# A change to a kernel

A Trainium2 kernel in Tile. Each change is traced through the code before it is run; then its result is given, and at the end why.

## The inputs

From the reference program:

~~~python
D_MODEL = 1024
BATCH = 1
SEQ = 512
DEPTH = 2
N_MIXERS = 2
MLA_HEADS = 8
MLA_Q_LORA = 256
MLA_KV_LORA = 256
MLA_NOPE = 128
MLA_ROPE = 64
MLA_V = 128
ROPE_THETA = 10000.0
Q_BLOCK = 128
HGRN_HEADS = 8
HGRN_DK = D_MODEL // HGRN_HEADS
HGRN_DV = D_MODEL // HGRN_HEADS
HGRN_CHUNK = 64
D_FF = ((8 * D_MODEL // 3 + 255) // 256) * 256
D_PLE = 256
LN_EPS = 1e-5
RMS_EPS = 1e-6
DEEPNORM_ALPHA = (2 * DEPTH) ** 0.25
DEEPNORM_BETA = (8 * DEPTH) ** -0.25
N_MLA_LAYERS = (DEPTH + N_MIXERS - 1) // N_MIXERS
N_HGRN_LAYERS = DEPTH // N_MIXERS
kernel_name = 'hybrid_mla_hgrn2_deepnorm_ple'
_drawn_inputs = setup_inputs
def setup_inputs(seed: int = 0) -> dict:
    key = jax.random.key(seed)
    ks = jax.random.split(key, 24)
    def w(k, shape, fan_in, scale=1.0):
        return jax.random.normal(k, shape, jnp.float32) * (fan_in ** -0.5) * scale
    def gain(k, shape):
        return 1.0 + 0.05 * jax.random.normal(k, shape, jnp.float32)
    def bias(k, shape):
        return 0.02 * jax.random.normal(k, shape, jnp.float32)
    NM, NH = N_MLA_LAYERS, N_HGRN_LAYERS
    return {
        'x': jax.random.normal(ks[0], (BATCH, SEQ, D_MODEL), jnp.float32),
        'p': jax.random.normal(ks[1], (DEPTH, BATCH, SEQ, D_PLE), jnp.float32),
        'positions': jnp.tile(jnp.arange(SEQ, dtype=jnp.int32)[None, :], (BATCH, 1)),
        'mla_w_dqkv': w(ks[2], (NM, D_MODEL, MLA_Q_LORA + MLA_KV_LORA + MLA_ROPE), D_MODEL),
        'mla_q_norm': gain(ks[3], (NM, MLA_Q_LORA)),
        'mla_kv_norm': gain(ks[4], (NM, MLA_KV_LORA)),
        'mla_w_uq': w(ks[5], (NM, MLA_Q_LORA, MLA_HEADS * (MLA_NOPE + MLA_ROPE)), MLA_Q_LORA),
        'mla_w_ukv': w(ks[6], (NM, MLA_KV_LORA, MLA_HEADS * (MLA_NOPE + MLA_V)), MLA_KV_LORA),
        'mla_w_o': w(ks[7], (NM, MLA_HEADS * MLA_V, D_MODEL), MLA_HEADS * MLA_V, DEEPNORM_BETA),
        'hgrn_w_in': w(ks[8], (NH, D_MODEL, 2 * HGRN_HEADS * HGRN_DK + 2 * HGRN_HEADS * HGRN_DV), D_MODEL),
        'hgrn_lb_logits': 0.1 * jax.random.normal(ks[9], (DEPTH, HGRN_HEADS * HGRN_DK), jnp.float32),
        'hgrn_out_norm': gain(ks[10], (NH, HGRN_HEADS * HGRN_DV)),
        'hgrn_w_o': w(ks[11], (NH, HGRN_HEADS * HGRN_DV, D_MODEL), HGRN_HEADS * HGRN_DV, DEEPNORM_BETA),
        'ffn_w_in': w(ks[12], (DEPTH, D_MODEL, 2 * D_FF), D_MODEL),
        'ffn_w_down': w(ks[13], (DEPTH, D_FF, D_MODEL), D_FF, DEEPNORM_BETA),
        'ln_mix_g': gain(ks[14], (DEPTH, D_MODEL)),
        'ln_mix_b': bias(ks[15], (DEPTH, D_MODEL)),
        'ln_ffn_g': gain(ks[16], (DEPTH, D_MODEL)),
        'ln_ffn_b': bias(ks[17], (DEPTH, D_MODEL)),
        'ple_w_proj': w(ks[18], (DEPTH, D_PLE, D_MODEL), D_PLE),
        'ple_w_gate': w(ks[19], (DEPTH, D_MODEL, D_MODEL), D_MODEL),
    }
def setup_inputs(seed=0):
    import zlib
    import numpy as np
    out = dict(_drawn_inputs(seed))
    spreads = {}
    factors = {'mla_q_norm': 8.0, 'mla_kv_norm': 8.0, 'hgrn_lb_logits': 8.0, 'hgrn_out_norm': 6.011}
    for name, (base, spread) in spreads.items():
        noise = np.random.default_rng([zlib.crc32(name.encode()), seed]).standard_normal(out[name].shape)
        drawn = base * np.exp(spread * noise) if base else spread * noise
        out[name] = __import__('jax').numpy.asarray(drawn.astype(out[name].dtype))
    for name, factor in factors.items():
        out[name] = (out[name] * factor).astype(out[name].dtype)
    return out
~~~

## The kernel

This version passes the check below. Parts that the changes do not touch are left out, as marked.

~~~python
import math
from contextlib import ExitStack
import numpy as np
import concourse.bacc as bacc
import concourse.bass as bass
import concourse.tile as tile
from concourse import mybir
from concourse._compat import with_exitstack
from concourse.bass_utils import run_bass_kernel_spmd
from concourse.masks import make_identity
F32 = mybir.dt.float32
F32R = mybir.dt.float32r
# ... lines 13 to 18 left out
P = 128
S = 512
D = 1024
NT = S // P
KC = D // P
DEPTH = 2
H = 8
NOPE = 128
ROPE = 64
HALF = ROPE // 2
DFF = 2816
NF = DFF // P
LN_EPS = 1e-5
RMS_EPS = 1e-6
ALPHA = (2 * DEPTH) ** 0.25
SM_SCALE = (NOPE + ROPE) ** -0.5
# ... lines 35 to 41 stand in the diff
    getcontext().prec = 60
    pi = Decimal("3.14159265358979323846264338327950288419716939937510582097494")
    t = (Decimal(2) ** e) / (2 * pi)
    t -= t.to_integral_value(rounding="ROUND_HALF_EVEN")
    out = []
    for bits in (12, 24, 36):
        w = (t * 2 ** bits).to_integral_value(rounding="ROUND_HALF_EVEN") / Decimal(2) ** bits
        out.append(float(w))
        t -= w
    return out
# ... lines 52 to 63 stand in the diff
        self.ps = pool("ps", bufs=4, space=bass.MemoryType.PSUM)
        self.n = 0
        self.pend = []
    def nm(self, s):
        self.n += 1
# ... lines 69 to 76 stand in the diff
        return self.sm.tile(shape, dt, tag=tag, bufs=bufs, name=self.nm(tag))
    def split(self, hi, lo, src, eng=None):
        self.nc.scalar.activation(hi, src, AF.Copy)
        (eng or self.nc.vector).tensor_tensor(out=lo, in0=src, in1=hi.bitcast(F32), op=ALU.subtract)
    def unit(self, src, pool=False):
        raw = self.wp.tile([P, 1024], F32, tag="raw", bufs=3, name=self.nm("raw"))
        self.nc.sync.dma_start(raw, src)
        hi = self.wp.tile([P, 1024], F32R, tag="whi", bufs=5, name=self.nm("whi"))
# ... lines 85 to 95 stand in the diff
        nc.vector.tensor_scalar(out=v, in0=src, scalar1=mul, scalar2=eps, op0=ALU.mult, op1=ALU.add)
        r = self.small([P, n], tag="rr")
        nc.gpsimd.tensor_tensor(out=r, in0=v, in1=self.mhalf[:, :n], op=ALU.pow)
        return r
    def consts(self):
        nc, cst = self.nc, self.cst
        warm = self.small([P, 1], tag="warm", bufs=1)
        nc.vector.memset(warm, 0.0)
        nc.scalar.activation(warm, warm, AF.Sin)
        self.mhalf = cst.tile([P, 8], F32, name="mhalf")
        nc.vector.memset(self.mhalf, -0.5)
        self.ident = cst.tile([P, P], F32, name="ident")
        make_identity(nc, self.ident)
        self.identb = cst.tile([P, P], BF16, name="identb")
        nc.vector.tensor_copy(self.identb, self.ident)
        self.cmask = cst.tile([P, P], BF16, name="cmask")
# ... lines 112 to 114 left out
        self.cmask_r = cst.tile([P, P], BF16, name="cmask_r")
# ... lines 116 to 118 left out
        self.lmask = cst.tile([P, NLEV, 2, P // 2], U8, name="lmask")
        self.lb = cst.tile([P, H], F32, name="lb")
# ... lines 121 to 131 left out
    def rope_tables(self, pos, invf):
        v = self.nc.vector
        W = [P, NT, HALF]
        cs = self.mid([P, 2, NT, HALF], tag="mb")
# ... lines 136 to 141 left out
        first = True
        for e in (20, 8, -4):
# ... lines 144 to 150 left out
            if first:
                v.tensor_copy(acc, prod)
            else:
                v.tensor_tensor(out=acc, in0=acc, in1=prod, op=ALU.add)
            first = False
            for w in c[1:]:
                v.scalar_tensor_tensor(out=acc, in0=pc, scalar=w, in1=acc, op0=ALU.mult, op1=ALU.add)
        v.scalar_tensor_tensor(out=acc, in0=rem, scalar=1.0 / (2 * math.pi), in1=acc, op0=ALU.mult, op1=ALU.add)
        lim = 0.49999997
        for dst, shift in ((self.cos, 0.25), (self.sin, 0.0)):
            v.tensor_scalar(out=prod, in0=acc, scalar1=shift, scalar2=None, op0=ALU.add)
            v.tensor_scalar(out=frac, in0=prod, scalar1=1.5 * 2.0 ** 23, scalar2=1.5 * 2.0 ** 23, op0=ALU.add, op1=ALU.subtract)
            v.tensor_tensor(out=prod, in0=prod, in1=frac, op=ALU.subtract)
            v.tensor_scalar(out=prod, in0=prod, scalar1=lim, scalar2=-lim, op0=ALU.min, op1=ALU.max)
            self.nc.scalar.activation(dst, prod, AF.Sin, scale=2 * math.pi)
    def lower_bounds(self, lg):
        v = self.nc.vector
        t = lambda tag: self.small([P, H], tag=tag, bufs=1)
        mx, e, s = t("lb_m"), self.small([P, DEPTH, H], tag="lb_e", bufs=1), t("lb_s")
        v.tensor_tensor(out=mx, in0=lg[:, 0], in1=lg[:, 1], op=ALU.max)
        v.tensor_tensor(out=e, in0=lg, in1=mx[:, None, :].broadcast_to([P, DEPTH, H]), op=ALU.subtract)
        self.nc.scalar.activation(e, e, AF.Exp)
        v.tensor_tensor(out=s, in0=e[:, 0], in1=e[:, 1], op=ALU.add)
        v.reciprocal(s, s)
        v.tensor_tensor(out=e, in0=e, in1=s[:, None, :].broadcast_to([P, DEPTH, H]), op=ALU.mult)
# ... lines 176 to 189 stand in the diff
        for args in self.pend:
# ... lines 191 to 221 stand in the diff
        for t in range(NT):
            n = 256 if t in cut else 512
            for c in range(0, 512, n):
                ps = self.bank()[:, :n]
# ... lines 226 to 274 stand in the diff
                self.mm3(acc[t][n], [z[:, t * P:(t + 1) * P] for z in h],
                         [z[:, n * 512:(n + 1) * 512] for z in w], k == 0, k == NF - 1)
        for k in range(NF - NL):
            w, h = self.unit(self.i["ffn_w_down"][l, k]), hsplit(k)
            for t in range(NT):
                part(k, t, h, w)
        last = [(k, self.unit(self.i["ffn_w_down"][l, k]), hsplit(k)) for k in range(NF - NL, NF)]
        for t in range(NT):
            for k, w, h in last:
                part(k, t, h, w)
            self.flush()
# ... lines 286 to 292 stand in the diff
        praw = self.mid([P, 2, S])
# ... lines 294 to 321 stand in the diff
        v = self.nc.vector
        tmp = self.mid([P, 4, int(np.prod(shape[1:]))])
        a, b, c, d = (tmp[:, k] for k in range(4))
        r = lambda z: z.rearrange("p (a b) -> p a b", b=HALF)
        v.tensor_tensor(out=r(a), in0=t1, in1=cos, op=ALU.mult)
        v.tensor_tensor(out=r(b), in0=t2, in1=sin, op=ALU.mult)
        v.tensor_tensor(out=r(c), in0=t2, in1=cos, op=ALU.mult)
        v.tensor_tensor(out=r(d), in0=t1, in1=sin, op=ALU.mult)
        self.nc.gpsimd.tensor_tensor(out=dst[:, :, 0, 0:HALF], in0=r(a), in1=r(b), op=ALU.subtract)
        self.nc.gpsimd.tensor_tensor(out=dst[:, :, 0, HALF:ROPE], in0=r(c), in1=r(d), op=ALU.add)
        self.nc.scalar.activation(dst[:, :, 1, :], dst[:, :, 0, :], AF.Copy)
    def mla(self):
# ... lines 334 to 353 stand in the diff
            if kc < KC - NL:
                for t in range(NT):
                    down(kc, t, w)
            if kc == 2:
# ... lines 358 to 371 stand in the diff
                nc.scalar.activation(junk[:, :256], dq[t][n][:, :256], AF.Square, accum_out=ss[:, n:n + 1])
            r = self.rstd(ss, 1.0 / 256, RMS_EPS, 2)
            cn = self.small([P, 512], tag="t2", bufs=T2)
            for n in range(2):
                sl = slice(n * 256, (n + 1) * 256)
                nc.vector.scalar_tensor_tensor(out=cn[:, sl], in0=dq[t][n][:, :256], scalar=r[:, n:n + 1], in1=gn[:, sl],
                                               op0=ALU.mult, op1=ALU.mult)
                nc.vector.tensor_copy(kr[:, t, n * HALF:(n + 1) * HALF], dq[t][n][:, 256:288])
# ... lines 380 to 387 stand in the diff
            ps = self.bank()
            for k in range(2):
                self.mm3(ps, [z[:, k, t * P:(t + 1) * P] for z in cq], [z[:, k * 512:(k + 1) * 512] for z in wr], k == 0, k == 1)
            qd = self.mid([P, H, 2, ROPE])
            pv = ps.rearrange("p (h r) -> p h r", r=ROPE)
            cb_ = self.cos[:, t][:, None, :].broadcast_to([P, H, HALF])
            sb_ = self.sin[:, t][:, None, :].broadcast_to([P, H, HALF])
            self.rotate(qd, pv[:, :, :HALF], pv[:, :, HALF:], cb_, sb_, [P, H, HALF])
            return qd
        def rope_qT(t, qd):
            for g in range(2):
                qp = self.bank("tp")
# ... lines 400 to 406 stand in the diff
            for n in range(2):
                ps = self.bank()
# ... lines 409 to 424 stand in the diff
                rope_qT(t - 1, qd[t - 1])
        kps = self.bank("tp")
# ... lines 427 to 433 stand in the diff
            if h % 2 == 0 and q == 0:
                wqk[h // 2] = [z.rearrange("p (h q k f) -> p h q k f", h=2, q=2, k=2) for z in self.unit(i["mla_w_qk"][h // 2])]
            ps = self.bank()
            for k in range(2):
                self.mm3(ps, [z[:, h % 2, q, k] for z in wqk[h // 2]], [z[:, k] for z in (cq, ckv)[q]], k == 0, k == 1)
            tt = self.mid([P, 2, S], F32R)
            self.split(tt[:, 0], tt[:, 1], ps)
            nope[h, q] = (tt[:, 0], tt[:, 1])
        def softmax(h, t):
            nk = (t + 1) * P
# ... lines 444 to 451 stand in the diff
            nc.vector.tensor_scalar(out=mx[:, 1:2], in0=mx[:, 0:1], scalar1=-SM_SCALE, scalar2=None, op0=ALU.mult)
            ex = self.small([P, 512], tag="t2", bufs=T2)
            nc.scalar.activation(ex[:, :nk], ps[:, :nk], AF.Exp, bias=mx[:, 1:2], scale=SM_SCALE, accum_out=mx[:, 2:3])
            nc.vector.reciprocal(mx[:, 3:4], mx[:, 2:3])
            nc.vector.tensor_scalar(out=ex[:, :nk], in0=ex[:, :nk], scalar1=mx[:, 3:4], scalar2=None, op0=ALU.mult)
            return ex
        def turn(h, t, ex):
            if t == 0:
                wa = [self.mid([P, NT, 2, P], F32R, 'mb') for _ in range(2)]
                wb = self.mid([P, 2, 2, 2, P], F32R, 'mb')
                wTs[h] = [wa, (wb[:, 0], wb[:, 1])]
            tp = self.bank("tp")
            for j in range(t + 1):
                nc.tensor.transpose(out=tp[:, j * P:(j + 1) * P], in_=ex[:, j * P:(j + 1) * P], identity=self.ident)
            for j in range(0, t + 1, 2):
                m = min(2, t + 1 - j)
                dst = [z[:, t - j, :m] for z in wTs[h][j // 2]]
                self.split(dst[0], dst[1], tp[:, j * P:(j + m) * P].rearrange("p (a b) -> p a b", b=P))
# ... lines 470 to 478 stand in the diff
        project(0, 1)
        rope_qT(NT - 1, qd[NT - 1])
        exs = {}
        for n in range(H * NT + LAG + 1):
            if n < H * NT:
                h, t = divmod(n, NT)
                exs[n] = softmax(h, t)
                if h + 1 < H and t < 2:
# ... lines 487 to 491 left out
            if 0 <= m < H * NT:
                turn(m // NT, m % NT, exs.pop(m))
        return oT
    def hgrn(self, xT):
# ... lines 496 to 512 stand in the diff
            f = z[:, :W2].rearrange("p (b x w) -> p b x w", x=2, w=w)
            r = z[:, W2:].rearrange("p (b x w) -> p b x w", x=2, w=w)
# ... lines 515 to 522 stand in the diff
                h = 2 * p + hh
                hd = lambda z: z.rearrange("p (r c t) -> p c r t", r=2, t=P)[:, 2 * hh:2 * hh + 2]
                tok = lambda z: z.rearrange("p (c r t) -> p c r t", r=2, t=P)
                pf = []
                for q in range(2):
# ... lines 528 to 534 stand in the diff
                a_.activation(hd(F), pf[0], AF.Sigmoid)
                a_.activation(hd(K), pf[0], AF.Sigmoid, scale=-1.0)
                a_.activation(tok(sg), pf[1], AF.Sigmoid)
                v_.tensor_scalar(out=hd(F), in0=hd(F), scalar1=oml, scalar2=lb, op0=ALU.mult, op1=ALU.add)
                v_.tensor_scalar(out=hd(K), in0=hd(K), scalar1=oml, scalar2=None, op0=ALU.mult)
                v_.tensor_tensor(out=hd(A), in0=pf[1], in1=tok(sg), op=ALU.mult)
                v_.tensor_tensor(out=hd(Q), in0=hd(A), in1=hd(F), op=ALU.mult)
            for r in range(2):
                hd = slice(r * W2, (r + 1) * W2)
                ps = self.bank("sc")
                for t in range(NT):
                    ts = slice(r * W2 + t * P, r * W2 + (t + 1) * P)
                    nc.tensor.matmul(ps[:, t * P:(t + 1) * P], K[:, ts], A[:, ts], start=True, stop=True)
                v_.tensor_tensor(out=A[:, hd].rearrange("p (t s) -> p t s", s=P), in0=ps.rearrange("p (t s) -> p t s", s=P),
                                 in1=self.ident[:, None, :].broadcast_to([P, NT, P]), op=ALU.mult)
            fl = self.mid([P, 2 * S], tag="mb")
            o = 0
            for lev in range(NLEV):
                w = 1 << lev
                nb = S // w
                X = self.small([P, 512], tag="t2", bufs=T2)
                a_.activation(pair_view(*(X.rearrange("p (b x w) -> p b x w", x=2, w=w)[:, :, x, :] for x in range(2))),
                              both(K, w, 0), AF.Copy)
                ps = self.bank("sc")
                for c in range(4):
                    cs = [z[:, c * P:(c + 1) * P].rearrange("p (b x w) -> p b x w", x=2, w=w) for z in (Q[:, :W2], Q[:, W2:])]
                    nc.tensor.matmul(ps[:, c * P:(c + 1) * P], X[:, c * P:(c + 1) * P],
                                     pair_view(cs[0][:, :, 1, :], cs[1][:, :, 0, :]), start=True, stop=True)
                F2 = [z.rearrange("p (b x) -> p b x", x=2) for z in (F[:, :nb], F[:, nb:2 * nb])]
                bc = [P, nb // 2, w]
                fac = [pair_view(F2[0][:, :, x:x + 1].broadcast_to(bc), F2[1][:, :, 1 - x:2 - x].broadcast_to(bc)) for x in range(2)]
                qv, kv = both(Q, w, 1), both(K, w, 0)
                v_.tensor_tensor(out=kv, in0=kv, in1=fac[1], op=ALU.mult)
                v_.tensor_tensor(out=qv, in0=qv, in1=fac[0], op=ALU.mult)
                v_.copy_predicated(out=both(A, w, 1), mask=self.lmask[:, lev][:, :, None, :].broadcast_to([P, 2, 4, 64]),
# ... lines 570 to 572 left out
                Fv = F[:, :2 * nb].rearrange("p (b x) -> p b x", x=2)
                nc.gpsimd.tensor_tensor(out=Fn, in0=Fv[:, :, 0], in1=Fv[:, :, 1], op=ALU.mult)
                F = Fn
            for hh in range(2):
                h = 2 * p + hh
                hs = slice(h * P, (h + 1) * P)
                tile_of = lambda z, t: z[:, col(hh, t):col(hh, t) + P]
                kp = self.bank("tp")
                for t in range(NT - 1):
                    nc.tensor.transpose(out=kp[:, t * P:(t + 1) * P], in_=tile_of(K, t), identity=self.ident)
                ks = self.mid([P, 2, NT - 1, P], tag="mb")
                kT, Sx = ks[:, 0], ks[:, 1]
# ... lines 585 to 591 stand in the diff
                    v_.scalar_tensor_tensor(out=Sx[:, t], in0=Sx[:, t - 1], scalar=F[:, c:c + 1],
                                            in1=up[:, t * P:(t + 1) * P], op0=ALU.mult, op1=ALU.add)
# ... lines 594 to 600 stand in the diff
                junk = self.small([P, D], BF16, tag="t2", bufs=T2)
                for t in range(NT):
# ... lines 603 to 630 stand in the diff
                wo = self.i["hgrn_w_o"]
            xT = self.out_proj(oT, wo, x, 2 * l)
            xT = self.ffn(l, x, xT, 2 * l + 1)
            xT = self.ple(l, x, xT, l == DEPTH - 1)
# ... lines 635 to 637 left out
def token_order():
    t = np.arange(S).reshape(NT, P)
    t[1::2] = t[1::2, ::-1]
    return t.reshape(-1)
def layouts(x, p, positions, mla_w_dqkv, mla_q_norm, mla_kv_norm, mla_w_uq, mla_w_ukv, mla_w_o,
            hgrn_w_in, hgrn_lb_logits, hgrn_out_norm, hgrn_w_o, ffn_w_in, ffn_w_down,
# ... lines 644 to 649 left out
    o["x"] = c(x.reshape(NT, P, D).transpose(1, 0, 2))
    o["xT"] = c(x.T.reshape(KC, P, S).transpose(1, 0, 2))
    o["p"] = c(p.transpose(0, 2, 1).reshape(DEPTH, 2, P, S).transpose(0, 2, 1, 3))
    o["positions"] = c(positions.reshape(NT, P).T)
    o["inv_freq"] = c(np.broadcast_to((10000.0 ** (-np.arange(0, ROPE, 2) / ROPE)).astype(np.float32), (P, HALF)))
    o["lb_logits"] = c(a(hgrn_lb_logits).reshape(DEPTH, H, P).transpose(2, 0, 1))
    o["mla_norm"] = c(np.broadcast_to(np.concatenate([a(mla_q_norm)[0], a(mla_kv_norm)[0]]), (P, 512)))
    o["hgrn_out_norm"] = c(np.broadcast_to(a(hgrn_out_norm)[0], (P, D)))
    ln = []
# ... lines 659 to 663 left out
    for lev in range(NLEV):
        w = 1 << lev
        t = np.arange(P).reshape(-1, 2, w)
        lo, up = t[:, 0].reshape(1, -1), t[:, 1].reshape(1, -1)
# ... lines 668 to 671 left out
    o["mla_w_dqkv"] = c(np.concatenate([w[:, :256], w[:, 512:544], w[:, 256:512], w[:, 544:]], 1).reshape(KC, P, 576))
    uq = a(mla_w_uq)[0].reshape(2, P, H, NOPE + ROPE)
    ukv = a(mla_w_ukv)[0].reshape(2, P, H, 2, NOPE)
    qk = np.stack([uq[..., :NOPE], ukv[:, :, :, 0]])
    o["mla_w_qk"] = c(qk.reshape(2, 2, P, H // 2, 2, P).transpose(3, 2, 4, 0, 1, 5).reshape(H // 2, P, 1024))
    o["mla_w_qr"] = c(uq[..., NOPE:].transpose(1, 0, 2, 3).reshape(P, 1024))
    def halves(w):
        n = w.shape[0] // 256
        return w.reshape(n, 2, P, 2, 512).transpose(3, 0, 2, 1, 4).reshape(2, n, P, 1024)
    def blocks(w):
        n = w.shape[1] // P
        return w.reshape(KC, P, n, P).transpose(2, 1, 0, 3).reshape(n, P, 1024)
    o["mla_w_v"] = c(halves(ukv[:, :, :, 1].reshape(256, D))[:, 0])
    o["mla_w_o"] = c(halves(a(mla_w_o)[0]))
    w = a(hgrn_w_in)[0]
    o["hgrn_w_fq"] = c(np.stack([blocks(w[:, D:2 * D]), blocks(w[:, :D])], 1))
    o["hgrn_w_v"] = c(halves(w[:, 2 * D:3 * D]))
    o["hgrn_w_g"] = c(halves(w[:, 3 * D:]))
    o["hgrn_w_o"] = c(halves(a(hgrn_w_o)[0]))
    w = a(ffn_w_in)
    o["ffn_w_in"] = c(np.stack([np.stack([blocks(w[l][:, :DFF]), blocks(w[l][:, DFF:])], 1) for l in range(DEPTH)]))
    o["ffn_w_down"] = c(a(ffn_w_down).reshape(DEPTH, NF, P, D))
    o["ple_w_proj"] = c(np.stack([halves(a(ple_w_proj)[l])[:, 0] for l in range(DEPTH)]))
# ... lines 695 to 701 stand in the diff
    with tile.TileContext(nc) as tc:
        trunk(tc, ins, out)
    r = run_bass_kernel_spmd(nc, [arrays], core_ids=[0])
    y = r.results[0]["out"].transpose(1, 0, 2).reshape(S, D)
    return np.ascontiguousarray(y[np.argsort(token_order())])[None]
~~~

## The check

Each version is built for the chip and then run in the instruction-level simulator with its race detector on. The run must end, and the outputs must be finite and agree with the reference within bounds. A version can fail by a data race, a semaphore race, a deadlock, NaN or inf, wrong values, a read of memory that it has not written, or a refusal by the build. The simulator fills memory that was never written with NaN and refuses most reads of bytes that still belong to an earlier tile. Tile gives a tile its slot at its first write; tiles of one tag take their slots in the order in which the code first writes them, while other ready work may be reordered; a deadlock over slots is found when the kernel is built.

## Change 1, to the kernel above

~~~diff
--- before.py
+++ after.py
@@ -35,7 +35,8 @@
 NLEV = 7
 NEG = -1e30
 T2 = 4
-MID_BUFS = {"ma": 4, "mb": 5}
+MID_BUFS = {"ma": 5, "mb": 5}
+SLOTS = 14
 PSUM_BUFS = {"ps": 3, "sc": 2, "tp": 2, "wg": 1}
 def _turn_words(e):
     from decimal import Decimal, getcontext
@@ -52,12 +53,62 @@
 def pair_view(u, v):
     assert u.ap == v.ap
     return bass.AP(u.tensor, u.offset, [u.ap[0], (v.offset - u.offset, 2), *u.ap[1:]])
+class Rows:
+    def __init__(self, b, dt=F32):
+        self.z = [b.slot([P, 2, D], dt) for _ in range(NT // 2)]
+    def __call__(self, t, cols=slice(None)):
+        return self.z[t // 2][:, t % 2, cols]
+class Pair:
+    def __init__(self, b):
+        self.b = b
+        self.z = [[b.slot([P, 4, S], F32R) for _ in range(2)] for _ in range(KC // 4)]
+    def __call__(self, kc, cols=slice(None)):
+        return [z[:, kc % 4, cols] for z in self.z[kc // 4]]
+    def sink(self, t, n, ps):
+        hi, lo = (z[:, :, t * P:(t + 1) * P] for z in self.z[n])
+        self.b.split(hi, lo, ps)
+class Winograd:
+    def __init__(self, b):
+        self.b = b
+        two = lambda: [b.slot([P, 2, 4, 256], F32R) for _ in range(2)]
+        self.a1, self.s13, self.s24 = two(), two(), two()
+        self.a22 = b.slot([P, 2, 4, 256], F32R)
+        self.raw = [b.mid([P, 4, 256]) for _ in range(2)]
+        self.at = {}
+    def __call__(self, name):
+        if name == "A22":
+            return self.a22[:, 0], self.a22[:, 1]
+        z, n = {"A11": (self.a1, 0), "A12": (self.a1, 1), "S1": (self.s13, 0), "S3": (self.s13, 1),
+                "S2": (self.s24, 0), "S4": (self.s24, 1)}[name]
+        return z[0][:, n], z[1][:, n]
+    def sink(self, t, n, ps):
+        b, nc = self.b, self.b.nc
+        cs = slice(t % 2 * P, t % 2 * P + P)
+        if t < 2:
+            b.split(self.a1[0][:, n, :, cs], self.a1[1][:, n, :, cs], ps)
+            nc.scalar.activation(self.raw[n][:, :, cs], ps, AF.Copy)
+            return
+        if n == 0:
+            a21 = b.small([P, 4, P], tag="t2", bufs=T2)
+            nc.scalar.activation(a21, ps, AF.Copy)
+            sx = b.mid([P, 2, 4, P], tag="mb")
+            nc.vector.tensor_tensor(out=sx[:, 1], in0=self.raw[0][:, :, cs], in1=ps, op=ALU.subtract)
+            self.at[t] = a21, sx
+            return
+        a21, sx = self.at.pop(t)
+        sy = b.mid([P, 2, 4, P], tag="mb")
+        nc.vector.tensor_tensor(out=sx[:, 0], in0=ps, in1=a21, op=ALU.add)
+        nc.vector.tensor_tensor(out=sy[:, 0], in0=ps, in1=sx[:, 1], op=ALU.subtract)
+        b.split(self.a22[:, 0, :, cs], self.a22[:, 1, :, cs], ps)
+        nc.gpsimd.tensor_tensor(out=sy[:, 1], in0=self.raw[1][:, :, cs], in1=sy[:, 0], op=ALU.subtract)
+        b.split(self.s13[0][:, :, :, cs], self.s13[1][:, :, :, cs], sx)
+        b.split(self.s24[0][:, :, :, cs], self.s24[1][:, :, :, cs], sy)
 class Builder:
     def __init__(self, ctx, tc, ins, out):
         self.tc, self.nc, self.i, self.out = tc, tc.nc, ins, out
         pool = lambda name, **kw: ctx.enter_context(tc.tile_pool(name=name, **kw))
         self.cst = pool("cst", bufs=1)
-        self.big = pool("big", bufs=6)
+        self.big = pool("big", bufs=SLOTS)
         self.wp = pool("wp", bufs=5)
         self.t4 = pool("t4", bufs=4)
         self.sm = pool("sm", bufs=4)
@@ -69,8 +120,8 @@
         return f"{s}_{self.n}"
     def bank(self, tag="ps"):
         return self.ps.tile([P, 512], F32, tag=tag, bufs=PSUM_BUFS[tag], name=self.nm(tag))
-    def bigt(self, shape, dt=F32):
-        return self.big.tile(shape, dt, tag="big", name=self.nm("big"))
+    def slot(self, shape, dt=F32):
+        return self.big.tile(shape, dt, tag="big", bufs=SLOTS, name=self.nm("big"))
     def mid(self, shape, dt=F32, tag="ma"):
         return self.t4.tile(shape, dt, tag=tag, bufs=MID_BUFS[tag], name=self.nm(tag))
     def small(self, shape, dt=F32, tag="sm", bufs=4):
@@ -85,11 +136,11 @@
         lo = self.wp.tile([P, 1024], F32R, tag="wlo", bufs=5, name=self.nm("wlo"))
         self.split(hi, lo, raw, self.nc.gpsimd if pool else None)
         return hi, lo
-    def mm3(self, ps, a, b, start, stop):
+    def mm3(self, ps, a, b, start, stop, more=False):
         mm = self.nc.tensor.matmul
-        mm(ps, a[0], b[0], start=start, stop=False)
-        mm(ps, a[0], b[1], start=False, stop=False)
-        mm(ps, a[1], b[0], start=False, stop=stop)
+        mm(ps, a[0], b[0], start=start, stop=False, skip_group_check=more)
+        mm(ps, a[0], b[1], start=False, stop=False, skip_group_check=more)
+        mm(ps, a[1], b[0], start=False, stop=stop, skip_group_check=more)
     def rstd(self, src, mul, eps, n):
         nc = self.nc
         v = self.small([P, n], tag="rv")
@@ -176,14 +227,11 @@
         v.tensor_tensor(out=s, in0=e[:, 0], in1=e[:, 1], op=ALU.add)
         v.tensor_tensor(out=self.lb, in0=s, in1=e[:, 0], op=ALU.subtract)
         v.tensor_scalar(out=self.oml, in0=self.lb, scalar1=-1.0, scalar2=1.0, op0=ALU.mult, op1=ALU.add)
-    def to_feat(self, src, dst, t, c0, n):
-        for g in range(0, n, 4):
-            m = min(4, n - g)
-            ps = self.bank("tp")
-            for c in range(m):
-                self.nc.tensor.transpose(out=ps[:, c * P:(c + 1) * P], in_=src[:, (g + c) * P:(g + c + 1) * P], identity=self.ident)
-            sl = (slice(None), slice(c0 + g, c0 + g + m), slice(t * P, (t + 1) * P))
-            self.split(dst[0][sl], dst[1][sl], ps.rearrange("p (c t) -> p c t", t=P)[:, :m])
+    def to_feat(self, src, sink, t, n):
+        ps = self.bank("tp")
+        for c in range(4):
+            self.nc.tensor.transpose(out=ps[:, c * P:(c + 1) * P], in_=src[:, c * P:(c + 1) * P], identity=self.ident)
+        sink(t, n, ps.rearrange("p (c t) -> p c t", t=P))
     def defer(self, *args):
         self.pend.append(args)
     def flush(self):
@@ -191,31 +239,30 @@
             self.to_feat(*args)
         self.pend = []
     def ln_params(self, idx):
-        g = self.cst.tile([P, D], F32, tag="ln_g", bufs=1, name=self.nm("lng"))
-        b = self.cst.tile([P, D], F32, tag="ln_b", bufs=1, name=self.nm("lnb"))
-        self.nc.sync.dma_start(g, self.i["ln"][2 * idx])
-        self.nc.sync.dma_start(b, self.i["ln"][2 * idx + 1])
-        return g, b
+        gb = self.slot([P, 2, D])
+        for n in range(2):
+            self.nc.sync.dma_start(gb[:, n], self.i["ln"][2 * idx + n])
+        return gb[:, 0], gb[:, 1]
     def ln_half(self, x, t, n, ps, st):
-        xs = x[:, t, n * 512:(n + 1) * 512]
+        xs = x(t, slice(n * 512, (n + 1) * 512))
         self.nc.vector.scalar_tensor_tensor(out=xs, in0=xs, scalar=ALPHA, in1=ps, op0=ALU.mult, op1=ALU.add,
                                             accum_out=st[:, n:n + 1])
-    def ln_finish(self, x, t, st, gb, xT):
+    def ln_finish(self, x, t, st, gb, sink):
         nc, v = self.nc, self.nc.vector
         junk = self.small([P, D], BF16, tag="t2", bufs=T2)
         v.tensor_tensor(out=st[:, 2:3], in0=st[:, 0:1], in1=st[:, 1:2], op=ALU.add)
         v.tensor_scalar(out=st[:, 2:3], in0=st[:, 2:3], scalar1=-1.0 / D, scalar2=None, op0=ALU.mult)
-        nc.scalar.activation(junk, x[:, t], AF.Square, bias=st[:, 2:3], accum_out=st[:, 3:4])
+        nc.scalar.activation(junk, x(t), AF.Square, bias=st[:, 2:3], accum_out=st[:, 3:4])
         r = self.rstd(st[:, 3:4], 1.0 / D, LN_EPS, 1)
         for n in range(2):
             sl = slice(n * 512, (n + 1) * 512)
-            xs = x[:, t, sl]
+            xs = x(t, sl)
             v.scalar_tensor_tensor(out=xs, in0=xs, scalar=st[:, 2:3], in1=gb[0][:, sl], op0=ALU.add, op1=ALU.mult)
         for n in range(2):
             sl = slice(n * 512, (n + 1) * 512)
-            xs = x[:, t, sl]
+            xs = x(t, sl)
             v.scalar_tensor_tensor(out=xs, in0=xs, scalar=r, in1=gb[1][:, sl], op0=ALU.mult, op1=ALU.add)
-            self.defer(xs, xT, t, 4 * n, 4)
+            self.defer(xs, sink, t, n)
     def new_stats(self):
         return self.small([P, 4], tag="lnst", bufs=6)
     def rows(self, lhs, units, consume, cut=()):
@@ -226,49 +273,117 @@
                 for u, w in enumerate(units):
                     for k in range(2):
                         kc = 2 * u + k
-                        a = [z[:, kc, t * P:(t + 1) * P] for z in lhs]
+                        a = lhs(kc, slice(t * P, (t + 1) * P))
                         b = [z[:, k * 512 + c:k * 512 + c + n] for z in w]
                         self.mm3(ps, a, b, kc == 0, kc == KC - 1)
                 self.flush()
                 consume(t, slice(c, c + n), ps)
     def out_proj(self, lhs, src, x, ln):
-        xT = self.pair()
+        xT = Winograd(self)
         gb = self.ln_params(ln)
         st = [self.new_stats() for _ in range(NT)]
         self.rows(lhs, [self.unit(src[0, u]) for u in range(4)], lambda t, c, ps: self.ln_half(x, t, 0, ps, st[t]))
         def fin(t, c, ps):
             self.ln_half(x, t, 1, ps, st[t])
-            self.ln_finish(x, t, st[t], gb, xT)
+            self.ln_finish(x, t, st[t], gb, xT.sink)
         self.rows(lhs, [self.unit(src[1, u], u % 2 == 0) for u in range(4)], fin)
         return xT
+    def gate_up(self, l, xT):
+        nc, v = self.nc, self.nc.vector
+        win = self.i["ffn_w_in"][l]
+        hT = []
+        N = 256
+        def prep(j):
+            ra, rb = (self.wp.tile([P, 1024], F32, tag="raw", bufs=3, name=self.nm("raw")) for _ in range(2))
+            nc.sync.dma_start(ra, win[j, 0])
+            nc.sync.dma_start(rb, win[j, 1])
+            wt = lambda tag: self.wp.tile([P, 1024], F32R, tag=tag, bufs=5, name=self.nm(tag))
+            h1, l1 = wt("whi"), wt("wlo")
+            self.split(h1, l1, ra)
+            ta, tb = self.mid([P, 1024]), self.mid([P, 1024])
+            lo, up = slice(0, 512), slice(512, 1024)
+            nc.gpsimd.tensor_tensor(out=ta[:, up], in0=rb[:, up], in1=rb[:, lo], op=ALU.subtract)
+            nc.gpsimd.tensor_tensor(out=ta[:, lo], in0=rb[:, lo], in1=ra[:, lo], op=ALU.subtract)
+            v.tensor_tensor(out=tb[:, lo], in0=ta[:, up], in1=ra[:, lo], op=ALU.add)
+            v.tensor_tensor(out=tb[:, up], in0=tb[:, lo], in1=ra[:, up], op=ALU.subtract)
+            b22 = self.mid([P, 2, 512], F32R)
+            self.split(b22[:, 0], b22[:, 1], rb[:, up])
+            h2, l2 = wt("whi"), wt("wlo")
+            self.split(h2, l2, ta)
+            h3, l3 = self.mid([P, 1024], F32R, "mb"), self.mid([P, 1024], F32R, "mb")
+            self.split(h3, l3, tb)
+            return {"B11": (h1[:, lo], l1[:, lo]), "B21": (h1[:, up], l1[:, up]), "B22": (b22[:, 0], b22[:, 1]),
+                    "T1": (h2[:, lo], l2[:, lo]), "T3": (h2[:, up], l2[:, up]),
+                    "T2": (h3[:, lo], l3[:, lo]), "T4": (h3[:, up], l3[:, up])}
+        def product(ps, s, t, more=False):
+            for kc in range(4):
+                self.mm3(ps[:, :N], [z[:, kc * P:(kc + 1) * P] for z in t], [z[:, kc] for z in s],
+                         kc == 0 and not more, kc == 3, more)
+        def block(j):
+            w = prep(j)
+            if j < 20 and j % 4 == 0:
+                hT.append(self.slot([P, 4, S]))
+            elif j == 20:
+                hT.append(self.mid([P, 2, S]))
+            h = hT[j // 4][:, j % 4]
+            part = lambda: self.small([P, N], tag="part", bufs=7)
+            copy = lambda dst, src: nc.scalar.activation(dst, src[:, :N], AF.Copy)
+            A, B = self.bank(), self.bank("sc")
+            g0 = part()
+            product(A, xT("A11"), w["B11"])
+            copy(g0, A)
+            def p2():
+                product(B, xT("A12"), w["B21"])
+                v.tensor_tensor(out=g0, in0=B[:, :N], in1=g0, op=ALU.add)
+                nc.scalar.activation(g0, g0, AF.Silu)
+            def p4():
+                d = self.bank("wg")
+                product(d, xT("A22"), w["T4"])
+                g1 = part()
+                copy(g1, d)
+                return g1
+            if j < 2:
+                p2()
+                self.flush()
+                yield
+                g1 = p4()
+                yield
+            C = self.bank()
+            u0, u1 = part(), part()
+            product(C, xT("S1"), w["T1"])
+            copy(u1, C)
+            if j >= 2:
+                p2()
+            product(A, xT("S2"), w["T2"], True)
+            copy(u0, A)
+            if j >= 2:
+                g1 = p4()
+            product(C, xT("S4"), w["B22"], True)
+            v.tensor_tensor(out=u0, in0=C[:, :N], in1=u0, op=ALU.add)
+            nc.gpsimd.tensor_tensor(out=h[:, :N], in0=u0, in1=g0, op=ALU.mult)
+            product(A, xT("S3"), w["T3"], True)
+            v.tensor_tensor(out=g1, in0=A[:, :N], in1=g1, op=ALU.subtract)
+            v.tensor_tensor(out=u1, in0=A[:, :N], in1=u1, op=ALU.add)
+            nc.scalar.activation(g1, g1, AF.Silu)
+            nc.gpsimd.tensor_tensor(out=h[:, N:], in0=u1, in1=g1, op=ALU.mult)
+            yield
+        first = [block(0), block(1)]
+        for _ in range(3):
+            for b in first:
+                next(b)
+        for j in range(2, NF):
+            for _ in block(j):
+                pass
+        return hT
     def ffn(self, l, x, xT, ln):
-        nc = self.nc
-        hT = [self.bigt([P, 8, S]), self.bigt([P, 8, S]), self.bigt([P, 6, S])]
-        NB = 2
-        def block(j, w, lo, n):
-            ps = [self.bank(), self.bank()]
-            for q in range(2):
-                for kc in range(KC):
-                    self.mm3(ps[q][:, :n], [z[:, kc * P:(kc + 1) * P] for z in w[q]],
-                             [z[:, kc, lo:lo + n] for z in xT], kc == 0, kc == KC - 1)
-            g = self.small([P, 512], tag="t2", bufs=T2)
-            nc.scalar.activation(g[:, :n], ps[0][:, :n], AF.Silu)
-            nc.vector.tensor_tensor(out=hT[j // 8][:, j % 8, lo:lo + n], in0=ps[1][:, :n], in1=g[:, :n], op=ALU.mult)
-        win = self.i["ffn_w_in"][l]
-        ws = [[self.unit(win[j, q], True) for q in range(2)] for j in range(NB)]
-        for lo in (0, 256):
-            for j in range(NB):
-                block(j, ws[j], lo, 256)
-                self.flush()
-        for j in range(NB, NF):
-            block(j, [self.unit(win[j, q]) for q in range(2)], 0, 512)
+        hT = self.gate_up(l, xT)
         gb = self.ln_params(ln)
-        yT = self.pair()
+        yT = Pair(self)
         acc = [(self.bank(f), self.bank(g)) for f, g in (("tp", "tp"), ("sc", "sc"), ("ps", "ps"), ("ps", "wg"))]
         NL = 3
         def hsplit(k):
             h = self.mid([P, 2, S], F32R)
-            self.split(h[:, 0], h[:, 1], hT[k // 8][:, k % 8, :])
+            self.split(h[:, 0], h[:, 1], hT[k // 4][:, k % 4, :])
             return h[:, 0], h[:, 1]
         def part(k, t, h, w):
             for n in range(2):
@@ -286,7 +401,7 @@
             st = self.new_stats()
             for n in range(2):
                 self.ln_half(x, t, n, acc[t][n], st)
-            self.ln_finish(x, t, st, gb, yT)
+            self.ln_finish(x, t, st, gb, yT.sink)
         return yT
     def ple(self, l, x, xT, last):
         nc = self.nc
@@ -294,28 +409,28 @@
         nc.sync.dma_start(praw, self.i["p"][l])
         pT = (self.mid([P, 2, S], F32R), self.mid([P, 2, S], F32R))
         self.split(pT[0], pT[1], praw)
-        pp = self.bigt([P, NT, D])
-        yT = None if last else self.pair()
+        pp = Rows(self)
+        yT = None if last else Pair(self)
         for n in range(2):
             w = self.unit(self.i["ple_w_proj"][l, n])
             for t in range(NT):
                 ps = self.bank()
                 for k in range(2):
                     self.mm3(ps, [z[:, k, t * P:(t + 1) * P] for z in pT], [z[:, k * 512:(k + 1) * 512] for z in w], k == 0, k == 1)
-                nc.scalar.activation(pp[:, t, n * 512:(n + 1) * 512], ps, AF.Copy)
+                nc.scalar.activation(pp(t, slice(n * 512, (n + 1) * 512)), ps, AF.Copy)
         self.flush()
         for n in range(2):
             def fin(t, c, ps):
                 sg = self.small([P, 512], tag="t2", bufs=T2)[:, c]
                 c = slice(n * 512 + c.start, n * 512 + c.stop)
                 nc.scalar.activation(sg, ps, AF.Sigmoid)
-                xs = x[:, t, c]
-                nc.vector.tensor_tensor(out=sg, in0=sg, in1=pp[:, t, c], op=ALU.mult)
+                xs = x(t, c)
+                nc.vector.tensor_tensor(out=sg, in0=sg, in1=pp(t, c), op=ALU.mult)
                 nc.vector.tensor_tensor(out=xs, in0=xs, in1=sg, op=ALU.add)
                 if yT is None:
                     nc.sync.dma_start(self.out[:, t, c], xs)
                 else:
-                    self.defer(xs, yT, t, 4 * n, 4)
+                    self.defer(xs, yT.sink, t, n)
             self.rows(xT, [self.unit(self.i["ple_w_gate"][l, n, u]) for u in range(4)], fin, (NT - 1,) if last and n else ())
         return yT
     def rotate(self, dst, t1, t2, cos, sin, shape):
@@ -334,20 +449,21 @@
         nc = self.nc
         i = self.i
         gn = self.mid([P, 512])
-        xr = self.bigt([P, KC, S])
-        xT = (self.bigt([P, KC, S], F32R), self.bigt([P, KC, S], F32R))
+        xr = [self.slot([P, 4, S]) for _ in range(2)]
+        xT = Pair(self)
         dq = [(self.bank(f), self.bank(g)) for f, g in (("tp", "tp"), ("sc", "sc"), ("ps", "ps"), ("ps", "wg"))]
         def down(kc, t, w):
             for n in range(2):
-                self.mm3(dq[t][n][:, :288], [z[:, kc, t * P:(t + 1) * P] for z in xT],
+                self.mm3(dq[t][n][:, :288], xT(kc, slice(t * P, (t + 1) * P)),
                          [z[:, n * 288:(n + 1) * 288] for z in w], kc == 0, kc == KC - 1)
         NL = 3
         ws = []
         for kc in range(KC):
-            nc.sync.dma_start(xr[:, kc], i["xT"][:, kc])
+            xk = xr[kc // 4][:, kc % 4]
+            nc.sync.dma_start(xk, i["xT"][:, kc])
             raw = self.wp.tile([P, 576], F32, tag="raw", bufs=3, name=self.nm("raw"))
             nc.sync.dma_start(raw, i["mla_w_dqkv"][kc])
-            self.split(xT[0][:, kc], xT[1][:, kc], xr[:, kc])
+            self.split(*xT(kc), xk)
             w = [self.wp.tile([P, 576], F32R, tag=g, bufs=5, name=self.nm(g)) for g in ("whi", "wlo")]
             self.split(w[0], w[1], raw)
             ws.append(w)
@@ -358,14 +474,14 @@
                 self.load_small()
                 nc.sync.dma_start(gn, i["mla_norm"])
         kr = self.mid([P, NT, ROPE])
-        cb = self.bigt([P, 2, 4, S], F32R)
-        cT = (cb[:, 0], cb[:, 1])
+        cT = [self.slot([P, 4, S], F32R) for _ in range(2)]
+        csink = lambda t, n, ps: self.split(*(z[:, :, t * P:(t + 1) * P] for z in cT), ps)
         cns = []
         for t in range(NT):
             for kc in range(KC - NL, KC):
                 down(kc, t, ws[kc])
             if t >= 2:
-                self.to_feat(cns[t - 2], cT, t - 2, 0, 4)
+                self.to_feat(cns[t - 2], csink, t - 2, 0)
             ss = self.small([P, 2], tag="ss")
             junk = self.small([P, D], BF16, tag="t2", bufs=T2)
             for n in range(2):
@@ -380,8 +496,8 @@
             cns.append(cn)
         cq = [z[:, 0:2] for z in cT]
         ckv = [z[:, 2:4] for z in cT]
-        qs = self.bigt([P, H, S], F32R)
-        vt = (self.bigt([P, NT, D], F32R), self.bigt([P, NT, D], F32R))
+        qs = [self.slot([P, 4, S], F32R) for _ in range(2)]
+        vt = (Rows(self, F32R), Rows(self, F32R))
         wr = self.unit(i["mla_w_qr"])
         wv = [self.unit(i["mla_w_v"][n]) for n in range(2)]
         def rope_q(t):
@@ -400,7 +516,7 @@
                 for h in range(4):
                     nc.tensor.transpose(out=qp[:, h * P:(h + 1) * P], in_=qd[:, 4 * g + h].rearrange("p a b -> p (a b)"), identity=self.ident)
                 q3 = qp.rearrange("p (h t) -> p h t", t=P)
-                dst = qs[:, 4 * g:4 * g + 4, t * P:(t + 1) * P]
+                dst = qs[g][:, :, t * P:(t + 1) * P]
                 nc.scalar.activation(dst, q3, AF.Copy)
                 nc.vector.tensor_tensor(out=dst[64:], in0=q3[64:], in1=dst[64:].bitcast(F32), op=ALU.subtract)
         def values(t):
@@ -409,16 +525,16 @@
                 for k in range(2):
                     self.mm3(ps, [z[:, k, t * P:(t + 1) * P] for z in ckv], [z[:, k * 512:(k + 1) * 512] for z in wv[n]], k == 0, k == 1)
                 sl = slice(n * 512, (n + 1) * 512)
-                self.split(vt[0][:, t, sl], vt[1][:, t, sl], ps)
+                self.split(vt[0](t, sl), vt[1](t, sl), ps)
         krd = self.mid([P, NT, 2, ROPE])
-        k1 = self.small([P, S], F32R, tag="k1", bufs=1)
-        k2 = self.small([P, S], F32R, tag="k2", bufs=1)
+        kk = self.slot([P, 2, S], F32R)
+        k1, k2 = kk[:, 0], kk[:, 1]
         qd = {}
         for t in range(NT):
             qd[t] = rope_q(t)
             values(t)
             if t < 2:
-                self.to_feat(cns[t + 2], cT, t + 2, 0, 4)
+                self.to_feat(cns[t + 2], csink, t + 2, 0)
             if t == 1:
                 self.rotate(krd, kr[:, :, :HALF], kr[:, :, HALF:], self.cos, self.sin, [P, NT, HALF])
             if t:
@@ -427,7 +543,7 @@
         for t in range(NT):
             nc.tensor.transpose(out=kps[:, t * P:(t + 1) * P], in_=krd[:, t].rearrange("p a b -> p (a b)"), identity=self.ident)
         self.split(k1, k2, kps)
-        oT = self.pair()
+        oT = Pair(self)
         nope = {}
         wqk = {}
         def project(h, q):
@@ -444,8 +560,8 @@
             ts = slice(t * P, (t + 1) * P)
             ps = self.bank("sc")
             self.mm3(ps[:, :nk], [z[:, ts] for z in nope[h, 0]], [z[:, :nk] for z in nope[h, 1]], True, False)
-            nc.tensor.matmul(ps[:, :nk], qs[:, h, ts], k1[:, :nk], start=False, stop=False)
-            nc.tensor.matmul(ps[:, :nk], qs[:, h, ts], k2[:, :nk], start=False, stop=False)
+            nc.tensor.matmul(ps[:, :nk], qs[h // 4][:, h % 4, ts], k1[:, :nk], start=False, stop=False)
+            nc.tensor.matmul(ps[:, :nk], qs[h // 4][:, h % 4, ts], k2[:, :nk], start=False, stop=False)
             nc.tensor.matmul(ps[:, ts], self.identb, (self.cmask, self.cmask_r)[t % 2], start=False, stop=True)
             mx = self.small([P, 4], tag="mx")
             nc.vector.tensor_reduce(out=mx[:, 0:1], in_=ps[:, :nk], op=ALU.max, axis=AX.X)
@@ -470,9 +586,9 @@
         def weigh(h):
             ps = self.bank("wg")
             for j in range(NT):
-                self.mm3(ps[:, j * P:], [z[:, j, h * P:(h + 1) * P] for z in vt],
+                self.mm3(ps[:, j * P:], [z(j, slice(h * P, (h + 1) * P)) for z in vt],
                          [z[:, j % 2:, j % 2] for z in wTs[h][j // 2]], j == 0, j == NT - 1)
-            self.split(oT[0][:, h], oT[1][:, h], ps)
+            self.split(*oT(h), ps)
         wTs = {}
         LAG = 3
         project(0, 0)
@@ -496,17 +612,17 @@
         nc = self.nc
         v_, a_ = nc.vector, nc.scalar
         i = self.i
-        onorm = self.cst.tile([P, D], F32, tag="ln_g", bufs=1, name="onorm")
+        onorm = self.slot([P, D])
         nc.sync.dma_start(onorm, i["hgrn_out_norm"])
         lm = self.mid([P, NLEV, 2, P // 2], I32)
         nc.sync.dma_start(lm, i["lmask"])
         nc.gpsimd.tensor_copy(self.lmask, lm)
-        vv = self.bigt([P, NT, D])
+        vv = Rows(self)
         for n in range(2):
             def fin(t, c, ps):
-                a_.activation(vv[:, t, n * 512:(n + 1) * 512], ps, AF.Copy)
+                a_.activation(vv(t, slice(n * 512, (n + 1) * 512)), ps, AF.Copy)
             self.rows(xT, [self.unit(i["hgrn_w_v"][n, u]) for u in range(4)], fin)
-        on = self.bigt([P, NT, D])
+        on = Rows(self)
         W2 = 4 * P
         col = lambda hh, t: (t % 2) * W2 + (2 * hh + t // 2) * P
         def both(z, w, up):
@@ -515,8 +631,8 @@
             return pair_view(f[:, :, up, :], r[:, :, 1 - up, :])
         for p in range(H // 2):
             if p % 2 == 0:
-                bt = self.bigt([P, 4, 2 * S])
-                Q, K, A, F = (bt[:, c] for c in range(4))
+                bt = [self.slot([P, 2, 2 * S]) for _ in range(2)]
+                Q, K, A, F = (z[:, c] for z in bt for c in range(2))
             else:
                 Q, K, A, F = (self.mid([P, 2 * S]) for _ in range(4))
             for hh in range(2):
@@ -528,7 +644,7 @@
                     w = self.unit(i["hgrn_w_fq"][h, q])
                     ps = self.bank()
                     for kc in range(KC):
-                        self.mm3(ps, [z[:, kc * P:(kc + 1) * P] for z in w], [z[:, kc] for z in xT], kc == 0, kc == KC - 1)
+                        self.mm3(ps, [z[:, kc * P:(kc + 1) * P] for z in w], xT(kc), kc == 0, kc == KC - 1)
                     pf.append(tok(ps))
                 lb, oml = self.lb[:, h:h + 1], self.oml[:, h:h + 1]
                 sg = self.small([P, 512], tag="t2", bufs=T2)
@@ -585,7 +701,7 @@
                 a_.activation(kT.rearrange("p a b -> p (a b)"), kp[:, :(NT - 1) * P], AF.Copy)
                 up = self.bank("tp")
                 for t in range(NT - 1):
-                    nc.tensor.matmul(up[:, t * P:(t + 1) * P], kT[:, t], vv[:, t, hs], start=True, stop=True)
+                    nc.tensor.matmul(up[:, t * P:(t + 1) * P], kT[:, t], vv(t, hs), start=True, stop=True)
                 v_.tensor_copy(Sx[:, 0], up[:, :P])
                 for t in range(1, NT - 1):
                     c = col(hh, t) // P
@@ -594,7 +710,7 @@
                 op = self.bank("wg")
                 for t in range(NT):
                     ts = slice(t * P, (t + 1) * P)
-                    nc.tensor.matmul(op[:, ts], tile_of(A, t), vv[:, t, hs], start=True, stop=t == 0)
+                    nc.tensor.matmul(op[:, ts], tile_of(A, t), vv(t, hs), start=True, stop=t == 0)
                     if t:
                         nc.tensor.matmul(op[:, ts], tile_of(Q, t), Sx[:, t - 1], start=False, stop=True)
                 ss = self.small([P, NT], tag="oss")
@@ -603,28 +719,27 @@
                     a_.activation(junk[:, :P], op[:, t * P:(t + 1) * P], AF.Square, accum_out=ss[:, t:t + 1])
                 r = self.rstd(ss, 1.0 / P, RMS_EPS, NT)
                 for t in range(NT):
-                    v_.scalar_tensor_tensor(out=on[:, t, hs], in0=op[:, t * P:(t + 1) * P], scalar=r[:, t:t + 1],
+                    v_.scalar_tensor_tensor(out=on(t, hs), in0=op[:, t * P:(t + 1) * P], scalar=r[:, t:t + 1],
                                             in1=onorm[:, hs], op0=ALU.mult, op1=ALU.mult)
-        oT = self.pair()
+        oT = Pair(self)
         for n in range(2):
             def fin(t, c, ps):
                 sg = self.small([P, 512], tag="t2", bufs=T2)
                 a_.activation(sg, ps, AF.Silu)
-                os_ = on[:, t, n * 512:(n + 1) * 512]
+                os_ = on(t, slice(n * 512, (n + 1) * 512))
                 v_.tensor_tensor(out=os_, in0=os_, in1=sg, op=ALU.mult)
-                self.defer(os_, oT, t, 4 * n, 4)
+                self.defer(os_, oT.sink, t, n)
             self.rows(xT, [self.unit(i["hgrn_w_g"][n, u]) for u in range(4)], fin)
         return oT
-    def pair(self):
-        return self.bigt([P, KC, S], F32R), self.bigt([P, KC, S], F32R)
     def build(self):
         self.consts()
         x = xT = None
         for l in range(DEPTH):
             if l == 0:
                 oT = self.mla()
-                x = self.bigt([P, NT, D])
-                self.nc.sync.dma_start(x, self.i["x"])
+                x = Rows(self)
+                for n in range(2):
+                    self.nc.sync.dma_start(x.z[n], self.i["x"][:, 2 * n:2 * n + 2])
                 wo = self.i["mla_w_o"]
             else:
                 oT = self.hgrn(xT)
@@ -695,7 +810,7 @@
     o["ple_w_gate"] = c(np.stack([halves(a(ple_w_gate)[l]) for l in range(DEPTH)]))
     return o
 def kernel(**inputs):
-    nc = bacc.Bacc("TRN2", target_bir_lowering=False, num_devices=1)
+    nc = bacc.Bacc("TRN2", target_bir_lowering=False, num_devices=1, dynamic_dma_scratch_size=1024)
     arrays = layouts(**inputs)
     ins = {k: nc.dram_tensor(k, v.shape, mybir.dt.from_np(v.dtype), kind="ExternalInput").ap() for k, v in arrays.items()}
     out = nc.dram_tensor("out", (P, NT, D), F32, kind="ExternalOutput").ap()
~~~

### Trace

1. Diff in order.
- `MID_BUFS["ma"]` goes 4 to 5; `SLOTS = 14` replaces six 16 KiB `big` buffers.
- `Rows`, `Pair` and `Winograd` are new containers over `slot`.
- `mm3` gains `more`.
- `to_feat` takes a sink and one half `n`.
- `ln_params` moves from `cst` to a slot.
- `out_proj` returns a `Winograd`.
- `gate_up` computes seven products per feature block, with a new tag `part` (7 buffers) and banks `ps`, `sc`, `wg`.
- `hT` becomes five slots plus one `ma` tile.
- `mla`, `hgrn` and `ple` are re-indexed, and `k1`/`k2` move into a slot.
- `dynamic_dma_scratch_size=1024` is set.

2. Does it fit in SBUF? The largest slot shapes are `[P, 4, S]`, `[P, 2, D]`, `[P, 2, 4, 256]` and `[P, 2, 2 * S]`, each 8192 B. `big` was 6·16384 = 98304 and is 14·8192 = 114688, so +16384. `ma` adds 4096. `part` adds 7·1024 = 7168. Removing `ln_g`/`ln_b` gives back 8192, and `k1`/`k2` 4096. The net is +15360 B. The Trainium skill's SBUF page puts the descriptor scratch at 16 KiB per partition; 16384 − 1024 = 15360. If the argument is bytes per partition, growth equals the space freed and the earlier fit carries over. All printed DMAs are on `nc.sync`, and the DMA page says HWDGE has no SBUF descriptor ring, so a small scratch does not starve them.

3. Is the algebra right? `ra` holds gate weights: `lo` is B11, `up` is B21. `rb` holds up weights: B12 and B22. `ta[:, up]` = B22−B12 = T3 and `ta[:, lo]` = B12−B11 = T1. `tb[:, lo]` = T3+B11 = B22−T1 = T2, and `tb[:, up]` = T2−B21 = T4. The returned dictionary has the same halves.

4. Activation side: for t=2, n=0, `ps` is A21 and `sx[:, 1]` = A11−A21 = S3. For n=1, `sx[:, 0]` = A22+A21 = S1, `sy[:, 0]` = A22−S3 = S2, and `sy[:, 1]` = A12−S2 = S4. `__call__` maps index 0 to S1/S2 and 1 to S3/S4, agreeing with the splits. `cs` is 0:128 for t=2 and 128:256 for t=3, matching the columns of `raw` from t=0 and t=1.

5. Outputs: `g0` = A11·B11 + A12·B21, the gate for tokens 0–255. A then accumulates S2·T2, giving U2, which is copied to `u0`. C is S1·T1, copied to `u1`, then gains S4·B22; `u0` = C+U2 is C12. A gains S3·T3, giving U3; `g1` = U3−A22·T4 is C21, and `u1` = U3+S1·T1 is C22. The products land in `h[:, :N]` and `h[:, N:]`. All signs agree.

6. Does resumed accumulation add? The first product in A has `start=True` at kc=0; later ones pass `kc == 0 and not more` = False. The PSUM page says a matmul without the first flag adds where the bit is set and that engine reads leave bits alone. Each product covers columns 0:256 and 128 partitions, and A owns its bank, so no other start clears its bits. The copies between are tracked accesses of one tile; Tile orders them against the next matmul.

7. Are A22 and the S operands complete before use? `ln_finish` for t=3 leaves two deferred sinks. Block 0 runs A11·B11 and A12·B21 (written by t=0 and t=1), then `self.flush()`, then yields. Block 1 does its first stage. Only stage two calls `p4` with A22, and stage three uses S1. Three `next` calls match three yields.

8. Slots in `mla`: xr 2, xT 4, cT 2, qs 2 and vt 4 make 14. `kk` is fifteenth, but xr and xT have no reader after the `down` calls, all earlier. Then cT 2 + qs 2 + vt 4 + kk 1 + oT 4 = 13. The `x` DMAs want two more; one can wait for cT, whose last reader is `project(7, 1)`, with weights loaded earlier on the queue.

9. `out_proj`: oT 4 + x 2 + gb 1 + Winograd 7 = 14 exactly. `gate_up`: x 2 + 7 + hT 5 = 14, after oT and gb are done. The next gb waits for Winograd slots, all of whose readers precede it. Down stage: 2+5+1+4 = 12. `ple`: 4+2+2+4 = 12. `hgrn`: xT 4 + x 2 + onorm 1 + vv 2 + on 2 + bt 2 = 13; the p=2 `bt` reuses freed slots. No wait points forward.

10. Could `ma` deadlock? `raw` holds two until the t=3 sink. `prep(0)` precedes that flush and takes `ta`, `tb`, `b22`: 2+3 = 5, exactly the new count. Block 1's prep follows the flush. In the down stage `hT[5]` plus three held `hsplit` tiles make 4.

11. `mb`: sx/sy of t=2 plus h3/l3 make 4; after t=2 ends, sx/sy of t=3 plus block 0's pair make 4; block 1's pair waits only on sinks already issued. Block 2 waits on finished block 0. `whi`: four units plus `h1` is 5, and `h2` waits on matmuls issued earlier. `raw` of `wp` is read only inside each prep.

12. `part`: stages one and two hold g0, g0, g1, g1; block 0 adds u1 and u0 for 6; block 1's u1 is the seventh and its u0 waits for block 0's results, already issued. PSUM: A0, A1, C0 fill `ps`; C1 waits for A0 or C0, whose readers are in block 0. `wg` passes from d0 to d1 after a copy. Middle block j=10 writes `hT[2][:, 2]`; last j=21 writes `hT[5][:, 1]`, and `hsplit(21)` reads the same.

13. Operand legality: new GpSimd operations read only `ra`, `rb`, `raw`, `sy`, `u`, `g`, all SBUF. New Vector operations take at most one PSUM input. PSUM writes come only from TensorE. `split` over `s13[...][:, :, :, cs]` has three free dimensions whose outer two merge.

14. Re-indexing: `Pair.sink` uses `self.z[n]`, holding chunks 4n to 4n+3, as `__call__` reads them. `bt` yields four views in order Q, K, A, F, and each `pair_view` stays inside one tile. `qs[g]` for heads 4g onward matches `qs[h // 4][:, h % 4, ts]`. The `x` DMAs fill t=0,1 and t=2,3. Left-out lines could still name `bigt` or `pair`; the printed ones do not.

15. Weighing: no fault is found. The riskiest access is the resumed accumulation into A and C, closed by `kc == 0 and not more` in a private bank. Next is `ma` at exactly five, closed by the flush before block 1's prep. What remains is the zero-growth space sum and slight extra rounding from the differences, limited by three-term products. The forecast is a pass.

Verdict before the run: it passes the check (chance of passing: 84 in 100).

### Result

The version passed the check. It also gave the right result on a Trainium2 chip.

## Why change 1 passed

A near version deadlocked:

~~~text
DeadlockException: Deadlock detected!
Tile wg_439_2272 (needed by I-2273, InstMatmult from kernel.py::141) is waiting for a slot of tag 'wg' of pool 'ps' (bufs=1); all of that tag's slots are held by wg_437_2257.
Tile ps_443_2345 (needed by I-2347, InstMatmult from kernel.py::141) is waiting for a slot of tag 'ps' of pool 'ps' (bufs=3); all of that tag's slots are held by ps_413_2146, ps_433_2226, ps_441_2287.
Tile t2_438_2270 (needed by I-2271, InstActivation from kernel.py::342) is waiting for a slot of tag 't2' of pool 'sm' (bufs=4); all of that tag's slots are held by t2_415_2148, t2_416_2149, t2_435_2228, t2_436_2229.
[cut]
~~~

From that version to this one (the hunks that bear on the fault; 2 others are left out):

~~~diff
--- before.py
+++ after.py
@@ -327,43 +327,44 @@
                 hT.append(self.mid([P, 2, S]))
             h = hT[j // 4][:, j % 4]
-            two = lambda: self.small([P, 2, N], tag="t2", bufs=T2)
+            part = lambda: self.small([P, N], tag="part", bufs=7)
+            copy = lambda dst, src: nc.scalar.activation(dst, src[:, :N], AF.Copy)
             A, B = self.bank(), self.bank("sc")
-            c, g = two(), two()
-            product(A, xT("A11"), w["B11"], True, False)
-            nc.scalar.activation(c[:, 0], A[:, :N], AF.Copy)
+            g0 = part()
+            product(A, xT("A11"), w["B11"])
+            copy(g0, A)
             def p2():
-                product(B, xT("A12"), w["B21"], True, True)
-                v.tensor_tensor(out=g[:, 0], in0=B[:, :N], in1=c[:, 0], op=ALU.add)
-                nc.scalar.activation(g[:, 0], g[:, 0], AF.Silu)
+                product(B, xT("A12"), w["B21"])
+                v.tensor_tensor(out=g0, in0=B[:, :N], in1=g0, op=ALU.add)
+                nc.scalar.activation(g0, g0, AF.Silu)
             def p4():
-                Dp = self.bank("wg")
-                product(Dp, xT("A22"), w["T4"], True, True)
-                d = two()
-                nc.scalar.activation(d[:, 0], Dp[:, :N], AF.Copy)
-                return d
+                d = self.bank("wg")
+                product(d, xT("A22"), w["T4"])
+                g1 = part()
+                copy(g1, d)
+                return g1
             if j < 2:
                 p2()
                 self.flush()
                 yield
-                d = p4()
+                g1 = p4()
                 yield
             C = self.bank()
-            e = two()
-            product(C, xT("S1"), w["T1"], True, False)
-            nc.scalar.activation(e[:, 0], C[:, :N], AF.Copy)
+            u0, u1 = part(), part()
+            product(C, xT("S1"), w["T1"])
+            copy(u1, C)
             if j >= 2:
                 p2()
-            product(A, xT("S2"), w["T2"], False, False)
-            nc.scalar.activation(c[:, 1], A[:, :N], AF.Copy)
+            product(A, xT("S2"), w["T2"], True)
+            copy(u0, A)
             if j >= 2:
-                d = p4()
-            product(C, xT("S4"), w["B22"], False, True)
-            v.tensor_tensor(out=e[:, 1], in0=C[:, :N], in1=c[:, 1], op=ALU.add)
-            nc.gpsimd.tensor_tensor(out=h[:, :N], in0=e[:, 1], in1=g[:, 0], op=ALU.mult)
-            product(A, xT("S3"), w["T3"], False, True)
-            v.tensor_tensor(out=g[:, 1], in0=A[:, :N], in1=d[:, 0], op=ALU.subtract)
-            v.tensor_tensor(out=d[:, 1], in0=A[:, :N], in1=e[:, 0], op=ALU.add)
-            nc.scalar.activation(g[:, 1], g[:, 1], AF.Silu)
-            nc.gpsimd.tensor_tensor(out=h[:, N:], in0=d[:, 1], in1=g[:, 1], op=ALU.mult)
+                g1 = p4()
+            product(C, xT("S4"), w["B22"], True)
+            v.tensor_tensor(out=u0, in0=C[:, :N], in1=u0, op=ALU.add)
+            nc.gpsimd.tensor_tensor(out=h[:, :N], in0=u0, in1=g0, op=ALU.mult)
+            product(A, xT("S3"), w["T3"], True)
+            v.tensor_tensor(out=g1, in0=A[:, :N], in1=g1, op=ALU.subtract)
+            v.tensor_tensor(out=u1, in0=A[:, :N], in1=u1, op=ALU.add)
+            nc.scalar.activation(g1, g1, AF.Silu)
+            nc.gpsimd.tensor_tensor(out=h[:, N:], in0=u1, in1=g1, op=ALU.mult)
             yield
         first = [block(0), block(1)]
~~~

The easiest place to break is slot lifetime while `first = [block(0), block(1)]` runs the two blocks stage by stage. The near version drew `c`, `g`, `d` and `e` from `t2`, with 4 buffers. Stage one of both blocks takes two each: most likely `t2_415_2148`, `t2_416_2149`, `t2_435_2228` and `t2_436_2229`. Each `c` and `g` is still used in stage three. Block 0's `d`, likely `t2_438_2270`, needs a fifth slot in stage two. I-2271, its copy out of `Dp`, therefore cannot run. `wg_437_2257` is never released, so `wg_439_2272` waits. Block 0's stage three, which would free the `t2` slots and a `ps` bank for `ps_443_2345`, also cannot finish.

This version uses `part = lambda: self.small([P, N], tag="part", bufs=7)` and reuses each tile in place. Stages one and two hold `g0`, `g0`, `g1`, `g1`. Block 0's `u1` and `u0` make six, so block 0 finishes. Block 1's `u1` is the seventh, and its `u0` waits only for block 0's tiles, whose last readers come earlier in the code.

The rule comes from the stated Tile behaviour and the message: a first write needs a free slot, and when all of the tag's slots are held and the release of each depends on that write, none ever comes free.

The trace in hindsight. The forecast was right. Step 12 decided it: four `part` tiles after two stages, six with block 0's `u1` and `u0`, the seventh for block 1's `u1`, and an eighth that waits on earlier work. The near version fails the same kind of count: `c` and `g` of both blocks fill the four `t2` buffers after stage one, and block 0's `d` needs a fifth in stage two. Its bank count, A0, A1 and C0 filling `ps`, matches the three holders in the message. Step 15 ranked the resumed accumulation first, not this slot count.

Step 2 rested on a guess, "If the argument is bytes per partition"; the build shows that the tiles fit, not what the unit is. Step 14 left unseen lines open for `bigt` or `pair`; the passing run settles that for the lines it executes. The chip's right result settles the resumed sums for this run.

To carry over. When two generator blocks are interleaved over one tag, count the tiles of both that stay live at each yield, and check that the first block can reach its releases with the slots left.
